# A change to a kernel

A Trainium2 kernel in Tile. Each change is traced through the code before it is run; then its result is given, and at the end why.

## The inputs

From the reference program:

~~~python
D_MODEL = 1024
BATCH = 1
SEQ = 512
DEPTH = 1
D_CONV = D_MODEL // 2
CONV_WIDTH = 31
M_INNER = D_MODEL // 2
M_HEADS = 4
M_HEAD_DIM = M_INNER // M_HEADS
QK_CONV_WIDTH = 4
CHUNK = 64
N_GROUPS = 4
E_PER_GROUP = 8
N_EXPERTS = N_GROUPS * E_PER_GROUP
TOP_K = 2
D_EXPERT = D_MODEL // 2
EXPERT_ROWS = 128
RMS_EPS = 1e-6
LN_EPS = 1e-5
IN_WIDTHS = (D_CONV, D_CONV, M_INNER, M_INNER, M_INNER, M_INNER, M_HEADS, M_HEADS, D_MODEL, D_MODEL)
D_IN = 2 * D_CONV + 4 * M_INNER + 2 * M_HEADS + 2 * D_MODEL
DEPTH_2 = 2
N_A_LAYERS = DEPTH_2 // 2
N_B_LAYERS = DEPTH_2 - N_A_LAYERS
A_HEADS = 8
A_DK = 128
A_DV = 128
A_CONV = 4
A_CHUNK = 64
A_QK = A_HEADS * A_DK
A_V = A_HEADS * A_DV
A_IN = 2 * A_QK + 2 * A_V + 2 * A_HEADS
B_HEADS = 16
B_KV_HEADS = 4
B_GROUP = B_HEADS // B_KV_HEADS
B_DH = 64
B_WINDOW = 128
B_BLOCK = 128
FFN_DIM = 2816
FFN_CONV = 3
EPS = 1e-6
_drawn_inputs = setup_inputs
def setup_inputs(seed=0):
    out = dict(first_inputs(seed))
    for name, value in second_inputs(seed + 1).items():
        if name != "x":
            out[name + "_2"] = value
    return out
def setup_inputs(seed=0):
    import zlib
    import numpy as np
    out = dict(_drawn_inputs(seed))
    spreads = {}
    factors = {'g_norm1': 6.671,
     'conv_dw_b': 5.256,
     'conv_ln_g': 8.0,
     'conv_ln_b': 6.669,
     'qk_conv_b': 7.338,
     'm_norm_g': 8.0,
     'g_norm2': 3.239,
     'b_rg': 8.0,
     'b_re': 8.0,
     'kv_norm_2': 3.631,
     'kv_b_2': 3.668,
     'b_norm_2': 6.147,
     'b_b_q_2': 8.0,
     'b_b_o_2': 9.834,
     'f_conv_b_2': 2.992,
     'b_sinks_2': 7.7}
    for name, (base, spread) in spreads.items():
        noise = np.random.default_rng([zlib.crc32(name.encode()), seed]).standard_normal(out[name].shape)
        drawn = base * np.exp(spread * noise) if base else spread * noise
        out[name] = __import__('jax').numpy.asarray(drawn.astype(out[name].dtype))
    for name, factor in factors.items():
        out[name] = (out[name] * factor).astype(out[name].dtype)
    return out
~~~

## The kernel

This version passes the check below. Parts that the changes do not touch are left out, as marked.

~~~python
from contextlib import ExitStack
import numpy as np
import concourse.bass as bass
import concourse.tile as tile
from concourse import mybir
from concourse.masks import make_identity
F32 = mybir.dt.float32
F32R = mybir.dt.float32r
I32 = mybir.dt.int32
U8 = mybir.dt.uint8
ACTF = mybir.ActivationFunctionType
ALU = mybir.AluOpType
AX = mybir.AxisListType
PSUM = bass.MemoryType.PSUM
DRAM = bass.MemoryType.DRAM
T = 512
NT = 4
D = 1024
KD = 8
EPS = 1e-6
class Net:
    def __init__(self, ctx, tc, a):
        self.ctx, self.tc, self.nc, self.a = ctx, tc, tc.nc, a
        self.pools = {}
        self.n = 0
    def pool(self, name, bufs=1, space=None, ctx=None):
        kw = {} if space is None else {"space": space}
        p = (ctx or self.ctx).enter_context(self.tc.tile_pool(name=name, bufs=bufs, **kw))
        self.pools[name] = p
        return p
    def tl(self, pool, tag, shape, dt=F32, bufs=None):
        self.n += 1
        kw = {} if bufs is None else {"bufs": bufs}
        return self.pools[pool].tile(shape, dt, tag=tag, name=f"{tag}_{self.n}", **kw)
    def act(self, dt=F32, shape=(128, T)):
        return self.tl("act", "act", list(shape), dt)
    def small(self, shape, dt=F32, tag="small"):
        n = 1
        for x in shape[1:]:
            n *= x
        if n >= 64:
            return self.act(dt, shape)
        return self.tl("small", f"{tag}{shape[1:]}{dt}", list(shape), dt)
    def const(self, name, shape, dt=F32):
        return self.pools["cst"].tile(list(shape), dt, name=name, tag=name)
    def setup(self, raw=5, w=3, res=10):
        nc = self.nc
        self.pool("cst", 1)
        self.pool("small", 8)
        self.pool("res", res)
        self.pool("w", w)
        self.pool("raw", raw)
        self.pool("dram", 1, DRAM)
        self.ident = self.const("ident", [128, 128])
# ... lines 55 to 63 left out
    def res(self):
        return self.tl("res", "res", [128, T])
    def mm_ps(self):
        return self.tl("ps", "mm", [128, T], F32, bufs=3)
    def wk_ps(self):
        return self.tl("ps", "wk", [128, T], F32, bufs=self.n_wk)
    def raw(self, src, n):
        t = self.tl("raw", "raw", [128, 2048])
        self.nc.sync.dma_start(out=t[:, :n], in_=src)
        return t
    def split_w(self, src, n):
        hi = self.tl("w", "whi", [128, 1024], F32R)
        lo = self.tl("w", "wlo", [128, 1024], F32R)
        self.split(hi[:, :n], lo[:, :n], src)
        return hi, lo
    def split(self, hi, lo, src):
        self.nc.scalar.copy(out=hi, in_=src)
        self.nc.vector.tensor_tensor(out=lo, in0=src, in1=hi.bitcast(F32), op=ALU.subtract)
    def split_act(self, src, scale=None):
        hi, lo = self.act(F32R), self.act(F32R)
        if scale is None:
            self.split(hi, lo, src)
        else:
            self.nc.scalar.activation(out=hi, in_=src, func=ACTF.Copy, scale=scale)
            self.nc.vector.scalar_tensor_tensor(
                out=lo, in0=src, scalar=scale, in1=hi.bitcast(F32), op0=ALU.mult, op1=ALU.subtract)
        return hi, lo
    def dense(self, p, w, x, first=True, last=True, off=0):
        for _ in self.dense_steps(p, w, x, first, last, off):
            pass
    def dense_steps(self, p, w, x, first=True, last=True, off=0):
        wh, wl = w
        n = len(x)
        mm = self.nc.tensor.matmul
        for k, (xh, xl) in enumerate(x):
            s = slice(off + k * 128, off + (k + 1) * 128)
            mm(out=p, lhsT=wh[:, s], rhs=xh, start=first and k == 0, stop=False)
            yield
            mm(out=p, lhsT=wh[:, s], rhs=xl, start=False, stop=False)
            yield
            mm(out=p, lhsT=wl[:, s], rhs=xh, start=False, stop=last and k == n - 1)
            yield
    def rsqrt_cols(self, x, n, scale, eps):
        y = self.small([128, n], tag="rsqrt")
        for _ in self.rsqrt_steps(y, x, n, scale, eps):
            pass
        return y
# ... lines 111 to 131 left out
    def colsums(self, p, src, first=True, last=True, c0=0):
        for i in range(NT):
            self.nc.tensor.matmul(out=p[:, c0 + i:c0 + i + 1], lhsT=src[:, i * 128:(i + 1) * 128], rhs=self.ones,
                                  start=first and i == 0, stop=last and i == NT - 1)
# ... lines 136 to 150 left out
    def bcast_cols(self, r):
        p = self.wk_ps()
        for i in range(NT):
            self.nc.tensor.matmul(out=p[:, i * 128:(i + 1) * 128], lhsT=r[:, i:i + 1].to_broadcast([128, 128]),
                                  rhs=self.ident, start=True, stop=True)
        return p
    def bcast_sb(self, r):
        pb = self.bcast_cols(r)
        rb = self.act()
        self.nc.scalar.copy(out=rb, in_=pb)
        return rb
    def rms(self, hs, eps=EPS, direct=False):
        p = self.wk_ps()
        self.sumsq(p, hs, direct=direct)
        r = self.rsqrt_cols(p[:, :NT], NT, 1.0 / D, eps)
        return r, self.bcast_sb(r)
    def narrow(self, src, n, x):
        nc = self.nc
        mm = nc.tensor.matmul
        w = self.raw(src, KD * n)
        wc = self.tl("w", "whi", [128, 1024], F32R)[:, :KD * 2 * n].rearrange("p (k c) -> p k c", k=KD)
        wr = w[:, :KD * n].rearrange("p (k c) -> p k c", k=KD)
        self.split(wc[:, :, :n], wc[:, :, n:], wr)
# ... lines 174 to 197 left out
    def ffn(self, hs, gain, w_up, taps, bias, w_down):
# ... lines 199 to 201 left out
        NP = 22
        for half in range(2):
            av = []
            for i in range(half * 11, half * 11 + 11):
                w = self.raw(w_up(i), 2048)
                ys = []
                for j in range(2):
# ... lines 209 to 221 left out
            for m in range(KD):
                w = self.raw(w_down(half, m), 1408)
                p = self.mm_ps()
                for k0, k1 in ((0, 6), (6, 11)):
# ... lines 226 to 231 left out
        return hs
def merge(*gens, fill=None):
    lists = [(g, n) for g, n in gens if g is not None]
    m = len(lists)
    if fill is not None:
        lists.append(fill)
    done = [0] * len(lists)
    alive = [True] * len(lists)
# ... lines 240 to 246 left out
class Delta:
    def delta_consts(self):
        nc = self.nc
        t, c, x, lo, up = (self.act(I32, (128, 128)) for _ in range(5))
        nc.gpsimd.iota(t, pattern=[[0, 128]], base=0, channel_multiplier=1)
        nc.gpsimd.iota(c, pattern=[[1, 128]], base=0, channel_multiplier=0)
        nc.vector.tensor_tensor(out=x, in0=t, in1=c, op=ALU.bitwise_xor)
        nc.vector.tensor_tensor(out=lo, in0=t, in1=c, op=ALU.is_gt)
        nc.vector.tensor_tensor(out=up, in0=c, in1=t, op=ALU.is_gt)
        self.masks = self.const("masks", [128, 14, 64], U8)
        for l in range(7):
            y = self.act(I32, (128, 128))
            nc.vector.tensor_scalar(out=y, in0=x, scalar1=l, scalar2=None, op0=ALU.logical_shift_right)
            for j, m in enumerate((lo, up)):
                b = lambda t: t.rearrange("p (g e c) -> p g e c", e=2, c=1 << l)[:, :, j, :]
                nc.vector.scalar_tensor_tensor(out=self.masks[:, 2 * l + j].rearrange("p (g c) -> p g c", c=1 << l),
                                               in0=b(y), scalar=1.0, in1=b(m), op0=ALU.is_equal, op1=ALU.mult)
    def rows(self, name, p, n):
        nc = self.nc
        t = self.pools["act"].tile([40, T], F32R, tag=name, name=name, bufs=1)
        nc.gpsimd.memset(t.bitcast(F32), 0.0)
        nc.scalar.copy(out=t[0:n], in_=p[0:n])
        nc.vector.tensor_tensor(out=t[32:32 + n], in0=p[0:n], in1=t[0:n].bitcast(F32), op=ALU.subtract)
        return t
    def row_bcast(self, p, rows, h):
        self.nc.tensor.matmul(out=p, lhsT=self.pick[:, h:h + 1].to_broadcast([40, 128]), rhs=rows, start=True, stop=True)
    def delta(self, x2, gf, x, sums, w_gate16, w_head, taps, dtB, alogB, onorm, w_out):
# ... lines 274 to 279 left out
        ot = [None] * 8
        st = [{} for _ in range(8)]
        raws = {}
        qkv = lambda h: self.dl_proj(st[h], h, w_head, raws)
        ba = self.small([128, NT, 16])
        nc.vector.tensor_tensor(out=ba, in0=p[:, :64].rearrange("p (n c) -> p n c", n=NT),
                                in1=r.unsqueeze(2).to_broadcast([128, NT, 16]), op=ALU.mult)
        G = {}
# ... lines 288 to 321 left out
        on = []
        fill = self.dl_gates(w_head, ot, on)
        pre = lambda h: self.dl_pre(st[h], h)
        merge((qkv(1), 3), (pre(0), 2))
        for s in range(9):
            merge((qkv(s + 2) if s < 6 else None, 3), (pre(s + 1) if s < 7 else None, 2),
                  (self.dl_inv(st[s]) if s < 8 else None, 8), (self.dl_scan(st[s - 1], s - 1, ot) if s else None, 5),
                  fill=(fill, 4) if s > 5 else None)
        new = []
        todo = []
        def finish():
            k, p, wp = todo.pop(0)
            self.dense(p, wp, on[7:], first=False, off=7 * 128)
            t, h = self.act(), self.res()
            nc.vector.scalar_tensor_tensor(out=t, in0=x2[k], scalar=gf[:, k:k + 1], in1=rb1, op0=ALU.mult, op1=ALU.mult)
            nc.vector.tensor_tensor(out=h, in0=p, in1=t, op=ALU.add)
            new.append(h)
        while len(on) < 7:
            next(fill)
        for k in range(KD):
            if k % 2 == 0:
                w = self.raw(w_out(k // 2), 2048)
            p, wp = self.mm_ps(), self.split_w(w[:, (k % 2) * 1024:(k % 2) * 1024 + 1024], 1024)
            self.dense(p, wp, on[:7], last=False)
            todo.append((k, p, wp))
            if k == 2:
                for _ in fill:
                    pass
            if k > 1:
# ... lines 351 to 381 left out
    def dl_tile(self, w):
        nc = self.nc
        wp = self.split_w(w, 1024)
        p = self.mm_ps()
        self.dense(p, wp, self.dl_x)
        z = self.act()
        nc.vector.tensor_tensor(out=z, in0=p, in1=self.dl_rb, op=ALU.mult)
        return z
    def dl_proj(self, s, h, w_head, raws):
        nc = self.nc
        w = self.raw(w_head(h), 2048)
        for t, n in enumerate("qkv"):
            if n == "v":
                if h % 2 == 0:
                    raws["v"] = self.raw(w_head(8 + h // 2), 2048)
                w, e = raws["v"], h % 2
            else:
# ... lines 399 to 406 left out
    def dl_gates(self, w_head, ot, on):
        nc = self.nc
        for h in range(8):
            if h % 2 == 0:
                w = self.raw(w_head(12 + h // 2), 2048)
            z = self.dl_tile(w[:, (h % 2) * 1024:(h % 2) * 1024 + 1024])
            g = self.act()
# ... lines 414 to 424 left out
    def dl_pre(self, s, h):
# ... lines 426 to 432 left out
            sq = self.act()
            nc.scalar.activation(out=sq, in_=t, func=ACTF.Square)
            for n in range(NT):
                c = j * NT + n
                mm(out=p[:, c:c + 1], lhsT=bl(sq, n), rhs=self.ones, start=c == 0, stop=c == 2 * NT - 1)
        rs = self.rsqrt_cols(p[:, :8], 8, 1.0, EPS)
        rq = self.small([128, NT], tag="rq")
        nc.vector.tensor_scalar(out=rq, in0=rs[:, 0:4], scalar1=128.0 ** -0.5, scalar2=None, op0=ALU.mult)
        s["rq"] = rq
        rk = rs[:, 4:8]
        fe, fd = self.small([128, NT]), self.small([128, NT])
        nc.vector.scalar_tensor_tensor(out=fe, in0=rk, scalar=-1.0, in1=col("egc"), op0=ALU.mult, op1=ALU.mult)
        nc.vector.tensor_tensor(out=fd, in0=rk, in1=col("ek"), op=ALU.mult)
        pk = self.wk_ps()
        for n in range(NT):
            nc.tensor.transpose(out=bl(pk, n), in_=bl(s["k"], n), identity=self.ident)
        kn, kbe, kd = self.act(), self.act(), self.act()
        for o, f in ((kn, rk), (kbe, fe), (kd, fd)):
            nc.vector.tensor_tensor(out=b3(o), in0=b3(pk), in1=f.unsqueeze(2).to_broadcast([128, NT, 128]), op=ALU.mult)
        s["kd"] = kd
        pk2 = self.wk_ps()
        for n in range(NT):
            nc.tensor.transpose(out=bl(pk2, n), in_=bl(kn, n), identity=self.ident)
        kT = self.act()
        nc.scalar.copy(out=kT, in_=pk2)
        yield
        pb = self.wk_ps()
        self.row_bcast(pb, self.gc_rows, h)
        dt = self.act()
        for n in range(NT):
            nc.vector.tensor_scalar(out=bl(dt, n), in0=bl(pb, n), scalar1=G["gc"][:, n, h:h + 1], scalar2=0.0,
                                    op0=ALU.subtract, op1=ALU.min)
        nc.scalar.activation(out=dt, in_=dt, func=ACTF.Exp)
        DT = self.act()
        nc.gpsimd.affine_select(out=b3(DT), in_=b3(dt), pattern=[[0, NT], [1, 128]], compare_op=ALU.is_ge, fill=0.0,
                                base=0, channel_multiplier=-1)
        eg = self.act()
        nc.scalar.activation(out=eg, in_=pb, func=ACTF.Exp)
        qd = self.act()
        nc.vector.tensor_tensor(out=qd, in0=s["q"], in1=eg, op=ALU.mult)
        s["qd"] = qd
        pv = self.wk_ps()
        for n in range(NT):
            nc.tensor.transpose(out=bl(pv, n), in_=bl(s["v"], n), identity=self.ident)
        vt = self.act()
        nc.scalar.copy(out=vt, in_=pv)
        s["vt"] = vt
        pG = self.wk_ps()
        for n in range(NT):
            mm(out=bl(pG, n), lhsT=bl(kT, n), rhs=bl(kT, n), start=True, stop=True)
        NTt = self.act()
        for n in range(NT):
            nc.vector.scalar_tensor_tensor(out=bl(NTt, n), in0=bl(pG, n), scalar=G["nbeta"][:, n, h:h + 1],
                                           in1=bl(DT, n), op0=ALU.mult, op1=ALU.mult)
        pA = self.wk_ps()
        for n in range(NT):
            mm(out=bl(pA, n), lhsT=bl(kT, n), rhs=bl(s["q"], n), start=True, stop=True)
        aT = self.act()
        nc.vector.tensor_tensor(out=aT, in0=pA, in1=DT, op=ALU.mult)
        s["aT"] = aT
        s["N"], s["kbe"] = NTt, kbe
        yield
    def dl_inv(self, s):
        nc = self.nc
        mm = nc.tensor.matmul
        b3 = lambda t: t.rearrange("p (n c) -> p n c", n=NT)
        bl = lambda t, n: t[:, n * 128:n * 128 + 128]
        NTt, kbe = s["N"], s["kbe"]
        Tm, Um, Y = self.act(), self.act(), self.act()
        for t in (Tm, Um):
            nc.gpsimd.tensor_copy(out=b3(t), in_=self.ident.unsqueeze(1).to_broadcast([128, NT, 128]))
        nc.gpsimd.memset(Y, 0.0)
        half = lambda t, l, j: t.rearrange("p (n g e c) -> p n g e c", n=NT, e=2, c=1 << l)[:, :, :, j, :]
        c4 = lambda p, l: p[:, :256].rearrange("p (n g c) -> p n g c", n=NT, c=1 << l)
        def put(t, l, j, p):
            m = self.masks[:, 2 * l + j].rearrange("p (g c) -> p g c", c=1 << l)
            nc.vector.copy_predicated(out=half(t, l, j), mask=m.unsqueeze(1).to_broadcast([128, NT, 64 >> l, 1 << l]),
                                      data=p)
        pY = self.wk_ps()
        for n in range(NT):
            nc.tensor.transpose(out=bl(pY, n), in_=bl(NTt, n), identity=self.ident)
        put(Tm, 0, 0, half(pY, 0, 0))
        put(Um, 0, 1, half(NTt, 0, 1))
        yield
        for l in range(1, 7):
            q = lambda p, n: p[:, n * 64:n * 64 + 64]
            pY = self.wk_ps()
            for n in range(NT):
                mm(out=q(pY, n), lhsT=bl(NTt, n), rhs=half(Tm, l, 0)[:, n], start=True, stop=True)
            nc.scalar.copy(out=half(Y, l, 0), in_=c4(pY, l))
            if l < 6:
                pT = self.wk_ps()
                for n in range(NT):
                    mm(out=q(pT, n), lhsT=bl(Um, n), rhs=half(Y, l, 0)[:, n], start=True, stop=True)
                put(Tm, l, 0, c4(pT, l))
                pU = self.wk_ps()
                for n in range(NT):
                    nc.tensor.transpose(out=bl(pU, n), in_=bl(Tm, n), identity=self.ident)
                put(Um, l, 1, half(pU, l, 1))
            else:
                pU = self.wk_ps()
                for n in range(NT):
                    mm(out=q(pU, n), lhsT=bl(Y, n), rhs=half(Um, l, 1)[:, n], start=True, stop=True)
                put(Um, l, 1, c4(pU, l))
            yield
        pc = self.wk_ps()
        for n in range(NT):
            mm(out=bl(pc, n), lhsT=bl(kbe, n), rhs=bl(Um, n), start=True, stop=True)
        kc = self.act()
        nc.scalar.copy(out=kc, in_=pc)
        s["kc"], s["U"] = kc, Um
        yield
    def dl_scan(self, s, h, ot):
        nc, G = self.nc, self.G
        mm = nc.tensor.matmul
        b3 = lambda t: t.rearrange("p (n c) -> p n c", n=NT)
        bl = lambda t, n: t[:, n * 128:n * 128 + 128]
        po = self.tl("ps", "po", [128, T], F32, bufs=1)
        S = None
        for n in range(NT):
            pv = self.wk_ps()
            mm(out=pv[:, :128], lhsT=bl(s["U"], n), rhs=bl(s["vt"], n), start=True, stop=n == 0)
            if n:
                mm(out=pv[:, :128], lhsT=bl(s["kc"], n), rhs=S, start=False, stop=True)
            vn = self.tl("small", "s128", [128, 128], F32, bufs=6)
            nc.vector.tensor_scalar(out=vn, in0=pv[:, :128], scalar1=G["beta"][:, n, h:h + 1], scalar2=None, op0=ALU.mult)
            if n:
                mm(out=bl(po, n), lhsT=bl(s["qd"], n), rhs=S, start=True, stop=False)
            mm(out=bl(po, n), lhsT=bl(s["aT"], n), rhs=vn, start=n == 0, stop=True)
            if n < NT - 1:
                pS = pv[:, 128:256]
                mm(out=pS, lhsT=bl(s["kd"], n), rhs=vn, start=True, stop=True)
                S2 = self.tl("small", "s128", [128, 128], F32, bufs=6)
                if n:
                    nc.vector.scalar_tensor_tensor(out=S2, in0=S, scalar=G["egl"][:, n, h:h + 1], in1=pS,
                                                   op0=ALU.mult, op1=ALU.add)
                else:
                    nc.vector.tensor_copy(out=S2, in_=pS)
                S = S2
            yield
        ss = self.small([128, NT])
        for n in range(NT):
            j = self.tl("small", "s128", [128, 128], F32, bufs=6)
            nc.scalar.activation(out=j, in_=bl(po, n), func=ACTF.Square, accum_out=ss[:, n:n + 1])
        t, t2 = self.small([128, NT]), self.small([128, NT])
        nc.vector.tensor_tensor(out=t, in0=ss, in1=s["rq"], op=ALU.mult)
        nc.vector.tensor_tensor(out=t2, in0=t, in1=s["rq"], op=ALU.mult)
        ro = self.rsqrt_cols(t2, NT, 1.0 / 128, EPS)
        f = self.small([128, NT])
        nc.vector.tensor_tensor(out=f, in0=ro, in1=s["rq"], op=ALU.mult)
        o = self.act()
        nc.vector.tensor_tensor(out=b3(o), in0=b3(po), in1=f.unsqueeze(2).to_broadcast([128, NT, 128]), op=ALU.mult)
        ot[h] = o
        yield
NB = 16
FILL = 3 * [(6, 5, 5)] + 8 * [(4, 4, 4)] + 4 * [(3, 3, 3)] + 4 * [(2, 2, 1)]
class Attn:
    def attn_consts(self):
        nc = self.nc
        d = self.const("distM", [128, 256])
        nc.gpsimd.iota(d, pattern=[[-1, 256]], base=128, channel_multiplier=1,
                       allow_small_or_imprecise_dtypes=True)
        nc.gpsimd.affine_select(out=d, in_=d, pattern=[[-1, 256]], compare_op=ALU.is_ge, fill=1e30,
                                base=128, channel_multiplier=1)
        nc.gpsimd.affine_select(out=d, in_=d, pattern=[[1, 256]], compare_op=ALU.is_ge, fill=1e30,
                                base=-1, channel_multiplier=-1)
        self.distM = d
        self.qscale = self.const("qscale", [128, KD])
        self.nslope = self.const("nslope", [128, 16])
        for h in range(16):
            slope = 2.0 ** (-(h + 1) / 2)
            nc.gpsimd.memset(self.nslope[:, h:h + 1], -slope)
            o = 64 * (h % 2)
            nc.gpsimd.memset(self.qscale[o:o + 64, h // 2:h // 2 + 1], 0.125 / slope)
    def attn(self, hs, g_kv, g_q, w_k, b_k, w_v, bvB, w_q, b_q, sinkB, w_o, b_o):
        nc = self.nc
        mm = nc.tensor.matmul
        xq = [self.split_act(hs[k], g_q[:, k:k + 1]) for k in range(KD)]
        r, rb = self.rms(hs)
        bq = self.small([128, KD])
        nc.vector.tensor_tensor(out=bq, in0=b_q, in1=self.qscale, op=ALU.mult)
        nsink = self.small([128, 16])
        nc.vector.tensor_scalar(out=nsink, in0=sinkB, scalar1=-1.0, scalar2=None, op0=ALU.mult)
        qs, oT, new, held, raws = {}, [], [], {}, {}
        def weights(src, m):
            if m % 2 == 0:
                raws[0] = self.raw(src(m // 2), 2048)
            return self.split_w(raws[0][:, (m % 2) * 1024:(m % 2) * 1024 + 1024], 1024)
        def prep(kind, m):
            if kind < 2:
                return weights(w_q if kind == 0 else w_o, m)
        def turn(kind, m, wp):
            if kind == 0:
                p = self.mm_ps()
                steps = self.dense_steps(p, wp, xq)
                for _ in range(23):
                    next(steps)
                    yield
                for _ in steps:
                    pass
                z = self.act()
                nc.vector.tensor_tensor(out=z, in0=p, in1=rb, op=ALU.mult)
                nc.scalar.activation(out=z, in_=z, func=ACTF.Identity, scale=self.qscale[:, m:m + 1], bias=bq[:, m:m + 1])
                for o in range(2):
                    q = qs[2 * m + o] = self.act(F32R)
                    h, l = (slice(64 * e, 64 * e + 64) for e in (o, 1 - o))
                    nc.scalar.copy(out=q[h], in_=z[h])
                    nc.vector.tensor_tensor(out=q[l], in0=z[h], in1=q[h].bitcast(F32), op=ALU.subtract)
                yield
            elif kind == 1:
                held[m] = self.mm_ps(), wp
                yield from self.dense_steps(held[m][0], wp, oT[:4], last=False)
            else:
                yield from self.dense_steps(*held[m], oT[4:6], first=False, last=False, off=512)
        def turns(units):
            w = prep(*units[0])
            for i, u in enumerate(units):
                w2 = prep(*units[i + 1]) if i + 1 < len(units) else None
                yield from turn(*u, w)
                w = w2
        def fill(n):
            for _ in range(n):
                next(work, None)
        work = turns([(0, m) for m in range(KD)] + [(1, m) for m in range(3)] + [(2, m) for m in range(3)])
        fill(48)
        kk, zk = [None] * 4, []
        w = self.raw(w_k, 2048)
        wk = self.split_w(w[:, :1024], 1024)
        x = [self.split_act(hs[k], g_kv[:, k:k + 1]) for k in range(KD)]
        for j in range(2):
            if j:
                wk = self.split_w(w[:, 1024:], 1024)
            p = self.mm_ps()
            self.dense(p, wk, x)
            z = self.act()
            nc.vector.tensor_tensor(out=z, in0=p, in1=rb, op=ALU.mult)
            zk.append(z)
            nc.scalar.activation(out=z, in_=z, func=ACTF.Identity, bias=b_k[:, j:j + 1])
        w = self.raw(w_v, 2048)
        wv = [self.split_w(w[:, j * 1024:(j + 1) * 1024], 1024) for j in range(2)]
        vt = []
        for i in range(NT):
            p = self.mm_ps()
            for k in range(KD):
                xh, xl = x[k]
                wh, wl = wv[k // 4]
                ws = slice((k % 4) * 256, (k % 4) * 256 + 256)
                ts = slice(i * 128, i * 128 + 128)
                mm(out=p[:, :256], lhsT=xh[:, ts], rhs=wh[:, ws], start=k == 0, stop=False)
                mm(out=p[:, :256], lhsT=xh[:, ts], rhs=wl[:, ws], start=False, stop=False)
                mm(out=p[:, :256], lhsT=xl[:, ts], rhs=wh[:, ws], start=False, stop=k == KD - 1)
            if i % 2 == 0:
                v2 = self.act()
            v = v2[:, (i % 2) * 256:(i % 2) * 256 + 256]
            nc.vector.scalar_tensor_tensor(out=v, in0=p[:, :256], scalar=r[:, i:i + 1], in1=bvB,
                                           op0=ALU.mult, op1=ALU.add)
            vt.append(v)
        for j, z in enumerate(zk):
            for e in range(2):
                hi, lo = kk[2 * j + e] = self.act(F32R), self.act(F32R)
                f = slice(64 * e, 64 * e + 64)
                for o in (e, 1 - e):
                    nc.scalar.copy(out=hi[64 * o:64 * o + 64], in_=z[f])
                    nc.vector.tensor_tensor(out=lo[64 * o:64 * o + 64], in0=z[f], in1=hi[f].bitcast(F32), op=ALU.subtract)
        with self.tc.manual_schedule(engines={mybir.EngineType.PE}):
            st = {}
            for i in range(NB + 3):
                if i < NB:
                    g, n = divmod(i, NT)
                    if n == 0:
                        oT += [(self.act(F32R), self.act(F32R)) for _ in range(2)]
                    st[i] = dict(g=g, n=n)
                    self.attn_scores(st[i], [qs[4 * g + h] for h in range(4)], kk[g], nsink, sinkB)
                fill(FILL[i][0])
                if 0 <= i - 1 < NB:
                    self.attn_turn(st[i - 1])
                fill(FILL[i][1])
                if 0 <= i - 2 < NB:
                    self.attn_values(st[i - 2], vt)
                fill(FILL[i][2])
                if 0 <= i - 3:
                    self.attn_out(st.pop(i - 3), oT)
            for _ in work:
                pass
        for m in range(KD):
            if m in held:
                p, wp = held[m]
                self.dense(p, wp, oT[6:], first=False, off=768)
            else:
                wp = weights(w_o, m)
                p = self.mm_ps()
                self.dense(p, wp, oT)
            h = self.res()
            nc.vector.scalar_tensor_tensor(out=h, in0=p, scalar=b_o[:, m:m + 1], in1=hs[m], op0=ALU.add, op1=ALU.add)
            new.append(h)
        return new
    def attn_scores(self, s, qs, kk, nsink, sinkB):
        nc = self.nc
        g, n = s["g"], s["n"]
        nk = 256 if n else 128
        k0 = (n - 1) * 128 if n else 0
        dm = self.distM[:, 256 - nk:]
        qt = slice(n * 128, n * 128 + 128)
        mx = self.small([128, 4])
        ss = s["s"] = []
        col = [slice(j * 256, j * 256 + nk) for j in range(2)]
        ps = []
        for o in range(2):
            p = self.wk_ps()
            for j in range(2):
                for e in range(2):
                    nc.tensor.matmul(out=p[:, col[j]], lhsT=qs[2 * j + o][:, qt], rhs=kk[e][:, k0:k0 + nk],
                                     start=e == 0, stop=e == 1)
            ps.append(p)
        for o in range(2):
            t = self.act()
            for j in range(2):
                h = 2 * j + o
                nc.vector.tensor_tensor_reduce(out=t[:, col[j]], in0=ps[o][:, col[j]], in1=dm, scale=1.0, scalar=-3e38,
                                               op0=ALU.subtract, op1=ALU.max, accum_out=mx[:, h:h + 1])
            ss.append(t)
        hsl = slice(4 * g, 4 * g + 4)
        nm = self.small([128, 4])
        nc.vector.tensor_tensor(out=mx, in0=mx, in1=self.nslope[:, hsl], op=ALU.mult)
        nc.vector.tensor_tensor(out=nm, in0=mx, in1=nsink[:, hsl], op=ALU.min)
        es = self.small([128, 4])
        nc.vector.tensor_tensor(out=es, in0=nm, in1=sinkB[:, hsl], op=ALU.add)
        den = self.small([128, 4])
        for o in range(2):
            for j in range(2):
                h = 2 * j + o
                nc.scalar.activation(out=ss[o][:, col[j]], in_=ss[o][:, col[j]], func=ACTF.Exp,
                                     scale=2.0 ** (-(4 * g + h + 1) / 2), bias=nm[:, h:h + 1], accum_out=den[:, h:h + 1])
        nc.scalar.activation(out=es, in_=es, func=ACTF.Exp)
        nc.vector.tensor_tensor(out=den, in0=den, in1=es, op=ALU.add)
        s["rd"] = self.small([128, 4])
        nc.vector.reciprocal(out=s["rd"], in_=den)
    def attn_turn(self, s):
        nc = self.nc
        nb = 2 if s["n"] else 1
        pts = s["p"] = []
        for j in range(2):
            pt = self.wk_ps()
            t = self.act()
            for o in range(2):
                for b in range(nb):
                    c = slice(o * 256 + b * 128, o * 256 + b * 128 + 128)
                    nc.tensor.transpose(out=pt[:, c], in_=s["s"][j][:, c], identity=self.ident)
            v = lambda x: x if nb == 2 else x.rearrange("p (o k) -> p o k", o=2)[:, :, :128]
            if j == 0:
                nc.vector.tensor_copy(out=v(t), in_=v(pt))
            else:
                nc.scalar.copy(out=v(t), in_=v(pt))
            pts.append(t)
    def attn_values(self, s, vt):
        nc = self.nc
        g, n = s["g"], s["n"]
        nb = 2 if n else 1
        po = self.wk_ps()
        for hh in range(4):
            for b in range(nb):
                c = slice((hh // 2) * 256 + b * 128, (hh // 2) * 256 + b * 128 + 128)
                nc.tensor.matmul(out=po[:, hh * 64:hh * 64 + 64], lhsT=s["p"][hh % 2][:, c],
                                 rhs=vt[n - nb + 1 + b][:, g * 64:g * 64 + 64], start=b == 0, stop=b == nb - 1)
        s["o"] = self.act()
        nc.vector.tensor_tensor(out=s["o"][:, :256].rearrange("p (h d) -> p h d", h=4),
                                in0=po[:, :256].rearrange("p (h d) -> p h d", h=4),
                                in1=s["rd"].unsqueeze(2).to_broadcast([128, 4, 64]), op=ALU.mult)
    def attn_out(self, s, oT):
        n = s["n"]
        qt = slice(n * 128, n * 128 + 128)
        pq = self.wk_ps()
        for j in range(2):
            self.nc.tensor.transpose(out=pq[:, j * 128:j * 128 + 128], in_=s["o"][:, j * 128:j * 128 + 128],
                                     identity=self.ident)
        for j in range(2):
            hi, lo = oT[2 * s["g"] + j]
            self.split(hi[:, qt], lo[:, qt], pq[:, j * 128:j * 128 + 128])
def chain(*gens):
    for g in gens:
        yield from g
class Mixer:
    def ada_step(self, acc, w, cs, k):
        nc = self.nc
        if k == 0:
            nc.vector.tensor_scalar(out=acc, in0=w, scalar1=cs[:, k:k + 1], scalar2=None, op0=ALU.mult)
        else:
            nc.vector.scalar_tensor_tensor(out=acc, in0=w, scalar=cs[:, k:k + 1], in1=acc, op0=ALU.mult, op1=ALU.add)
    def ada_sum(self, accs):
        p = self.wk_ps()
        for j, t in enumerate(accs):
            self.nc.tensor.matmul(out=p[:, j:j + 1], lhsT=t, rhs=self.ones, start=True, stop=True)
        return p
    def ada_put(self, mod, p, b_ada, c, n):
        self.nc.vector.tensor_tensor(out=mod[:, c:c + n], in0=p[:, :n], in1=b_ada[:, c:c + n], op=ALU.add)
    def ada_part(self, w_ada, parts, cs, b_ada, mod):
        for i in parts:
            acc = self.tl("ada", "acc", [128, 1024], F32, 1)
            for k in range(KD):
                w = self.tl("ada", "ada", [128, 1024])
                self.nc.sync.dma_start(out=w, in_=w_ada(i, k // 2)[:, (k % 2) * 1024:(k % 2) * 1024 + 1024])
                self.ada_step(acc, w, cs, k)
                yield
            p = self.ada_sum([acc[:, j * 128:j * 128 + 128] for j in range(8)])
            self.ada_put(mod, p, b_ada, i * 8, 8)
            yield
    def ada_first(self, w_ada, cs, b_ada, mod, g_norm1, g1, xs, ts):
        nc = self.nc
        p = self.wk_ps()
        self.sumsq(p, xs, direct=True)
        r = self.small([128, NT], tag="r")
        norm = self.rsqrt_steps(r, p[:, :NT], NT, 1.0 / D, EPS)
        acc = self.tl("ada", "acc", [128, 1024], F32, 1)
        for k in range(KD):
            if k % 2 == 0:
                w = self.raw(w_ada(1, k // 2), 2048)
            self.ada_step(acc, w[:, (k % 2) * 1024:(k % 2) * 1024 + 1024], cs, k)
            if k > 1:
                next(norm, None)
                next(norm, None)
        for _ in norm:
            pass
        rb = self.bcast_sb(r)
        p1 = self.ada_sum([acc[:, j * 128:j * 128 + 128] for j in range(8)])
        p0 = self.wk_ps()
        for q in range(2):
            w = self.raw(w_ada(0, q), 2048)
            for k in range(4 * q, 4 * q + 4):
                for j in range(4):
                    c = (k % 4) * T + j * 128
                    nc.tensor.matmul(out=p0[:, j:j + 1], lhsT=w[:, c:c + 128], rhs=cs[:, k:k + 1],
                                     start=k == 0 and j == 0, stop=k == KD - 1 and j == 3)
        acc = self.act()
        for k in range(KD):
            t = self.act()
            nc.vector.tensor_tensor(out=t, in0=xs[k], in1=rb, op=ALU.mult)
            ts.append(t)
# ... lines 870 to 873 left out
            if k % 4 == 0:
                w = self.raw(w_ada(0, 2 + k // 4), 2048)
            self.ada_step(acc, w[:, (k % 4) * T:(k % 4 + 1) * T], cs, k)
        p2 = self.ada_sum([acc[:, j * 128:j * 128 + 128] for j in range(4)])
        self.ada_put(mod, p0, b_ada, 0, 4)
        self.ada_put(mod, p2, b_ada, 4, 4)
    def halved(self, name, t):
        o = self.const(name, t.shape)
        self.nc.vector.tensor_scalar(out=o, in0=t, scalar1=0.5, scalar2=None, op0=ALU.mult)
        return o
    def glu_conv(self, wab, x, taps, bias, us):
        nc = self.nc
        for i in range(4):
            w = self.raw(wab(i), 2048)
            zs = []
            for e in range(2):
# ... lines 890 to 979 left out
    def ml_proj(self, s, h, w_kqv, x, taps, bias):
        nc = self.nc
        for j in range(2):
            n = 2 - j
            w = self.raw(w_kqv(h, j), n * 1024)
            for e in range(n):
                wp = self.split_w(w[:, e * 1024:(e + 1) * 1024], 1024)
# ... lines 987 to 1005 left out
    def ml_head(self, s, h, g, out):
# ... lines 1007 to 1012 left out
        for n in range(NT):
            uc = self.ml_u[:, n, h:h + 1]
            wt = self.act()
            d = self.tl("small", "s128", [128, 128], F32, bufs=6)
            nc.scalar.activation(out=d, in_=bl(pM, n), func=ACTF.Relu, bias=self.ml_nu[:, n, h:h + 1])
            e = self.tl("small", "s128", [128, 128], F32, bufs=6)
            nc.scalar.activation(out=e, in_=d, func=ACTF.Exp, scale=-1.0)
            nc.gpsimd.affine_select(out=bl(wt, n), in_=e, pattern=[[1, 128]], compare_op=ALU.is_ge, fill=0.0,
                                    base=0, channel_multiplier=-1)
            if n < 3:
# ... lines 1023 to 1026 left out
            P = self.act()
# ... lines 1028 to 1043 left out
        nc.vector.reciprocal(out=r, in_=mx)
        st = self.small([128, NT, 6])
        ag = self.small([128, NT, 2])
        for n in range(NT):
            nc.vector.bn_stats(out=st[:, n, :], in_=bl(po, n))
            nc.vector.bn_aggr(out=ag[:, n, :], in_=st[:, n, :])
        r2, vr = self.small([128, NT]), self.small([128, NT])
        nc.vector.tensor_tensor(out=r2, in0=r, in1=r, op=ALU.mult)
# ... lines 1052 to 1067 left out
    def sig_tiles(self, ws, x, n, out):
        nc = self.nc
        for i in range(n // 2):
            w = self.raw(ws(i), 2048)
            for e in range(2):
                wp = self.split_w(w[:, e * 1024:(e + 1) * 1024], 1024)
                p = self.mm_ps()
                self.dense(p, wp, x)
                s = self.act()
                nc.scalar.activation(out=s, in_=p, func=ACTF.Tanh, scale=0.5)
                out.append(s)
                yield
    def mixer(self, c):
# ... lines 1081 to 1087 left out
        SP, DVE = mybir.EngineType.SP, mybir.EngineType.DVE
# ... lines 1089 to 1103 left out
        ys, ya, hm, so, sga, sgb = [], [], [None] * 4, [], [], []
        st = [{} for _ in range(4)]
        self.ml_gates(c["w_if"], x, c["b_if"])
        self.delta_consts()
        conv = self.long_conv(us, dw, c["dw_b"], ys)
        proj = [self.ml_proj(st[h], h, c["w_kqv"], x, c["qk_w"], c["qk_b"]) for h in range(4)]
        head = [self.ml_head(st[h], h, mg, hm) for h in range(4)]
        merge((chain(*proj), 12), (ada(3), 9), fill=(conv, 9))
        dense = chain(self.sig_tiles(c["w_o"], x, 4, so), self.sig_tiles(c["w_ga"], x, 8, sga),
                      self.sig_tiles(c["w_gb"], x, 8, sgb))
# ... lines 1114 to 1123 left out
        for f in range(KD):
            for _ in range(2):
                next(late, None)
            w = self.raw(c["w_ab"](f), 1024)
            wp = self.split_w(w[:, :1024], 1024)
            pa, pb = self.mm_ps(), self.mm_ps()
# ... lines 1130 to 1144 left out
        for f in range(KD):
            next(late, None)
            if f % 2 == 0:
                w = self.raw(c["w_out"](f // 2), 2048)
            wp = self.split_w(w[:, (f % 2) * 1024:(f % 2) * 1024 + 1024], 1024)
            p = self.mm_ps()
# ... lines 1151 to 1156 left out
NE = 32
R = 84
GR = 3
BIG = 1024.0
FAR = 4096.0
class Moe:
    def moe_prep(self):
        nc = self.nc
        c = {}
        for name, n, pattern, base, ch in (("rev", NE, [[-1, NE]], NE, 0), ("slot", R, [[1, R]], -int(BIG), 0),
                                           ("tokv", NT, [[-256, NT]], int(FAR), -2)):
            c[name] = self.const(name, [128, n])
            nc.gpsimd.iota(c[name], pattern=pattern, base=base, channel_multiplier=ch, allow_small_or_imprecise_dtypes=True)
        self.rev, self.slot, self.tokv = c["rev"], c["slot"], c["tokv"]
        self.yd = self.pools["dram"].tile([2 * T, D], F32, name="yd")
        self.qd = self.pools["dram"].tile([128, NE * 8], F32, name="qd")
        self.od = self.pools["dram"].tile([128, 16], F32, name="od")
# ... lines 1174 to 1205 left out
        def scaled(k):
            t, h = self.act(), self.act()
            nc.vector.tensor_tensor(out=t, in0=x1[k], in1=rb, op=ALU.mult)
            nc.scalar.activation(out=h, in_=t, func=ACTF.Identity, scale=self.gg2[:, k:k + 1], bias=self.sh2[:, k:k + 1])
            hs.append(h)
# ... lines 1211 to 1237 left out
    def router(self, r, out):
# ... lines 1239 to 1246 left out
        G, E = L[:, :, 0:4], L[:, :, 4:36]
# ... lines 1248 to 1264 left out
        OH, C = self.small([128, NT, NE]), self.small([128, NT + 1, NE])
# ... lines 1266 to 1285 left out
    def router_rest(self, G, gm, m0, m1, oh, pp):
# ... lines 1287 to 1302 left out
        V = []
        pp3 = pp[:, :128].rearrange("p (n e) -> p n e", n=NT)
        pr = self.tl("ps", "gu", [128, T], F32, bufs=4)
        for j in range(2):
            t, q, v, s = self.small([128, NT, NE]), self.small([128, NT]), self.small([128, NT, NE]), self.act()
# ... lines 1308 to 1340 left out
    def places(self, s, q):
        self.nc.vector.tensor_tensor(out=s, in0=self.slot.unsqueeze(1).to_broadcast([128, NT, R]),
                                     in1=q.unsqueeze(2).to_broadcast([128, NT, R]), op=ALU.is_equal)
    def ex_rows(self, hT, qs, xs):
        nc = self.nc
        n = len(qs)
        s = self.tl("y", "s", [128, NT, GR * R], F32R)
        for i, q in enumerate(qs):
            self.places(s[:, :, i * R:(i + 1) * R], q)
        for k in range(KD):
            p = self.tl("ps", "xg", [128, T], F32, bufs=2)
            for e in range(2):
                for i in range(NT):
# ... lines 1354 to 1360 left out
    def three(self, outs, l, w, first, last):
        (lh, ll), (wh, wl) = l, w
        for p, (x, y) in enumerate(((lh, wh), (lh, wl), (ll, wh))):
            for i, o in enumerate(outs):
                self.nc.tensor.matmul(out=o[:R], lhsT=x, rhs=y[:, i * T:(i + 1) * T], start=first and p == 0,
                                      stop=last and p == 2)
    def ex_up(self, xs, w_gu, side=lambda q: None):
        nc = self.nc
        pg = self.tl("ps", "gu", [128, T], F32, bufs=4)
        pu = self.tl("ps", "gu", [128, T], F32, bufs=4)
        for q in range(4):
            w = self.raw(w_gu(q), 2048)
            for j in range(2):
                k = 2 * q + j
# ... lines 1375 to 1382 left out
    def ex_turn(self, a):
        nc = self.nc
        p = self.tl("ps", "xg", [128, T], F32, bufs=2)
        for k in range(4):
            nc.tensor.transpose(out=p[:, k * R:(k + 1) * R], in_=a[:R, k * 128:k * 128 + 128], identity=self.ident[:R, :R])
        ah, al = self.act(F32R), self.act(F32R)
        self.split(ah[:, :4 * R], al[:, :4 * R], p[:, :4 * R])
        return ah, al
    def ex_down(self, a, w_dn, rows):
        nc = self.nc
        ah, al = a
        ys = [self.tl("ps", "py", [128, T], F32, bufs=2) for _ in range(2)]
        for q in range(2):
            w = self.raw(w_dn(q), 2048)
            for j in range(2):
                k = 2 * q + j
                wp = self.split_w(w[:, j * 1024:(j + 1) * 1024], 1024)
                self.three(ys, (ah[:, k * R:(k + 1) * R], al[:, k * R:(k + 1) * R]), wp, k == 0, k == 3)
        y = self.tl("y", "y", [128, D])
        for i in range(2):
            nc.scalar.copy(out=y[:R, i * T:(i + 1) * T], in_=ys[i][:R])
# ... lines 1404 to 1412 left out
        def side(q):
            nonlocal t
            next(rows, None)
            if q == 1 and a is not None:
                t = self.ex_turn(a)
# ... lines 1418 to 1431 left out
    def moe_more(self, hT, w_gu, w_dn):
# ... lines 1433 to 1435 left out
        with tc.For_i(0, n) as i:
# ... lines 1437 to 1442 left out
            for s in self.ex_rows(hT, [q], x):
                pass
            p = self.tl("ps", "gu", [128, T], F32, bufs=4)
            for t in range(NT):
                nc.tensor.matmul(out=p[:R, 0:1], lhsT=s[:, t, :R].bitcast(F32), rhs=qv[:, 4 + t:5 + t],
# ... lines 1448 to 1467 left out
        def first(j):
            for i in range(NT):
                a, b = ys[j, i, 0], ys[j, i, 1]
                nc.scalar.activation(out=a, in_=a, func=ACTF.Copy, scale=self.wt[:, i, 0:1])
                nc.vector.scalar_tensor_tensor(out=b, in0=b, scalar=self.wt[:, i, 1:2], in1=a, op0=ALU.mult, op1=ALU.add)
        def second(k):
            p = self.mm_ps() if k % 2 else self.wk_ps()
            for i in range(NT):
                c = (k % 4) * 128
                nc.tensor.transpose(out=p[:, i * 128:i * 128 + 128], in_=ys[k // 4, i, 1][:, c:c + 128], identity=self.ident)
            t = self.res()
            nc.vector.scalar_tensor_tensor(out=t, in0=p, scalar=mod[:, 40 + k:41 + k], in1=x1[k], op0=ALU.mult,
                                           op1=ALU.add)
            x2.append(t)
        def third(k):
            x.append(self.split_act(x2[k], gg[:, k:k + 1]))
            sq = self.act()
            nc.scalar.activation(out=sq, in_=x2[k], func=ACTF.Square)
            for i in range(NT):
                nc.tensor.matmul(out=sums[:, 2 * i:2 * i + 2], lhsT=sq[:, i * 128:i * 128 + 128], rhs=g2[:, k],
                                 start=k + i == 0, stop=k == KD - 1 and i == NT - 1)
# ... lines 1489 to 1498 left out
    def two_norms(self, sums):
        nc = self.nc
        sv = sums[:, :8].rearrange("p (n c) -> p c n", c=2)
        v = self.small([128, 2, NT])
        t = self.small([128, NT])
        nc.vector.tensor_scalar(out=v[:, 0], in0=sv[:, 0], scalar1=1.0 / D, scalar2=EPS, op0=ALU.mult, op1=ALU.add)
        nc.vector.tensor_scalar(out=t, in0=v[:, 0], scalar1=EPS, scalar2=None, op0=ALU.mult)
        nc.vector.scalar_tensor_tensor(out=v[:, 1], in0=sv[:, 1], scalar=1.0 / D, in1=t, op0=ALU.mult, op1=ALU.add)
        rr = self.rsqrt_cols(v.rearrange("p c n -> p (c n)"), 8, 1.0, 0.0)
        return rr[:, 0:4], rr[:, 4:8]
VEC = [("c", 8), ("b_ada", 48), ("g_norm1", 8), ("g_norm2", 8), ("g_final", 8), ("dw_b", 4), ("ln_g", 4), ("ln_b", 4),
# ... lines 1510 to 1512 left out
ROW = [("b_if", 8), ("b_r", 36), ("dt", 8), ("alog", 8), ("sink", 16), ("b_v", 256)]
def views(t, spec):
    out, o = {}, 0
    for name, n in spec:
        out[name] = t[:, o:o + n]
        o += n
    return out
# ... lines 1520 to 1527 left out
        def load_consts():
            nc.sync.dma_start(out=vec[:, 64:], in_=a["vec"][:, 64:])
            nc.sync.dma_start(out=row, in_=a["row"].to_broadcast([128, nr]))
# ... lines 1531 to 1589 left out
    def tiles(w):
        k, n = w.shape
        return w.reshape(k // 128, 128, n // 128, 128).transpose(2, 1, 0, 3).reshape(n // 128, 128, k)
    def pairs(t):
        return t.reshape(len(t) // 2, 2, 128, -1).transpose(0, 2, 1, 3).reshape(len(t) // 2, 128, -1)
# ... lines 1595 to 1631 left out
def kernel(**inputs):
# ... lines 1633 to 1636 left out
    for name, x in host_layout({k: np.asarray(v) for k, v in inputs.items()}).items():
        arrays[f"in_{name}_dram"] = x
        args[name] = nc.dram_tensor(f"in_{name}_dram", x.shape, mybir.dt.from_np(x.dtype), kind="ExternalInput").ap()
    args["out"] = nc.dram_tensor("out_0_dram", (KD, 128, T), F32, kind="ExternalOutput").ap()
# ... lines 1641 to 1645 left out
~~~

## The check

Each version is built for the chip and then run in the instruction-level simulator with its race detector on. The run must end, and the outputs must be finite and agree with the reference within bounds. A version can fail by a data race, a semaphore race, a deadlock, NaN or inf, wrong values, a read of memory that it has not written, or a refusal by the build. The simulator fills memory that was never written with NaN and refuses most reads of bytes that still belong to an earlier tile. Tile gives a tile its slot at its first write; tiles of one tag take their slots in the order in which the code first writes them, while other ready work may be reordered; a deadlock over slots is found when the kernel is built. The race detector takes semaphore waits and drains, with what follows from them, as order. Queue order serves between TensorE's matmuls and transposes, except in the row-tile case below; on another engine it does not order a compute instruction's write after an earlier compute instruction's read, whatever the distance. It also counts as data races, when nothing orders them, two engines on one PSUM bank and 32-partition quadrant, reads included; two matmuls from different row tiles of one tiling mode into one bank and quadrant; and two Pool instructions in which different Q7 cores both read or both write the same 16 partitions, the cores being counted from each operand's start partition. A wait on an engine's compute instruction covers its earlier compute instructions. Most reads of SBUF or PSUM bytes last written under another tensor's name are refused, padding included.

## Change 1, to the kernel above

~~~diff
--- before.py
+++ after.py
@@ -585,7 +585,8 @@
         ot[h] = o
         yield
 NB = 16
-FILL = 3 * [(6, 5, 5)] + 8 * [(4, 4, 4)] + 4 * [(3, 3, 3)] + 4 * [(2, 2, 1)]
+LAG = (2, 3, 4)
+FILL = 3 * [(6, 5, 5)] + 9 * [(4, 4, 4)] + 4 * [(3, 3, 3)] + 4 * [(1, 1, 1)]
 class Attn:
     def attn_consts(self):
         nc = self.nc
@@ -688,15 +689,16 @@
                                            op0=ALU.mult, op1=ALU.add)
             vt.append(v)
         for j, z in enumerate(zk):
+            kt = self.tl("raw", "raw", [128, 2048], F32R)
             for e in range(2):
-                hi, lo = kk[2 * j + e] = self.act(F32R), self.act(F32R)
+                hi, lo = kk[2 * j + e] = kt[:, e * 1024:e * 1024 + 512], kt[:, e * 1024 + 512:e * 1024 + 1024]
                 f = slice(64 * e, 64 * e + 64)
                 for o in (e, 1 - e):
                     nc.scalar.copy(out=hi[64 * o:64 * o + 64], in_=z[f])
                     nc.vector.tensor_tensor(out=lo[64 * o:64 * o + 64], in0=z[f], in1=hi[f].bitcast(F32), op=ALU.subtract)
         with self.tc.manual_schedule(engines={mybir.EngineType.PE}):
             st = {}
-            for i in range(NB + 3):
+            for i in range(NB + LAG[2]):
                 if i < NB:
                     g, n = divmod(i, NT)
                     if n == 0:
@@ -704,14 +706,14 @@
                     st[i] = dict(g=g, n=n)
                     self.attn_scores(st[i], [qs[4 * g + h] for h in range(4)], kk[g], nsink, sinkB)
                 fill(FILL[i][0])
-                if 0 <= i - 1 < NB:
-                    self.attn_turn(st[i - 1])
+                if 0 <= i - LAG[0] < NB:
+                    self.attn_turn(st[i - LAG[0]])
                 fill(FILL[i][1])
-                if 0 <= i - 2 < NB:
-                    self.attn_values(st[i - 2], vt)
+                if 0 <= i - LAG[1] < NB:
+                    self.attn_values(st[i - LAG[1]], vt)
                 fill(FILL[i][2])
-                if 0 <= i - 3:
-                    self.attn_out(st.pop(i - 3), oT)
+                if 0 <= i - LAG[2]:
+                    self.attn_out(st.pop(i - LAG[2]), oT)
             for _ in work:
                 pass
         for m in range(KD):
~~~

### Trace

1. The hunks in order.
 - Hunk 1 adds `LAG = (2, 3, 4)` and changes `FILL`: 9 middle entries instead of 8, and last entries `(1, 1, 1)` instead of `(2, 2, 1)`.
 - Hunk 2 moves the four hi/lo pairs of `kk` from eight `act` tiles of [128, 512] into two F32R tiles `kt` of [128, 2048], tag `raw` in pool `raw`. It also sets the loop bound to `NB + LAG[2]`, which is 20.
 - Hunk 3 puts `attn_turn` 2 blocks behind the scores, `attn_values` 3 behind and `attn_out` 4 behind; these were 1, 2 and 3.
 - No semaphore is written by hand.

2. Length of `FILL`: 3 + 9 + 4 + 4 = 20, and the loop runs i = 0..19, so `FILL[i]` stays in range. `attn_out` pops block i - 4: block 0 at i = 4, block 15 at i = 19. No `st` entry is popped before `attn_values` uses it, since values come at lag 3.

3. The `kt` slices. For e = 0, hi is columns 0:512 and lo is 512:1024; for e = 1, hi is 1024:1536 and lo is 1536:2048. They are disjoint and fill the 2048 columns.
 - Each pair is written on both partition halves by `for o in (e, 1 - e)`: `hi[64 * o:64 * o + 64]` by ScalarE and `lo[...]` by VectorE.
 - `lo` reads `hi[f]`, which is the o = e write and comes first. All 128 partitions of hi and lo are written, under the name `kt`, before `attn_scores` reads `kk[e][:, k0:k0 + nk]`.
 - `z[f]` and `hi[f]` start on the same partition, 64e, so the two SBUF inputs share a start quadrant.
 - F32R is 4 bytes, the same size as F32, so the raw slot size is unchanged.

4. Can the raw tag starve? Its first writes run: w_q pair 0, w_q pair 1, w_k, w_v, kt0, kt1, then the later w_q and w_o pairs. The default is `raw=5`; the actual argument of `setup` is in an omitted caller. With five slots, kt1 takes pair 0's slot, whose `split_w` readers belong to turns 0 and 1, already emitted by `fill(48)`. Afterwards two slots hold `kt` and three serve weights, of which one or two are live at a time. No cycle is visible.

5. Small tag [128, 4], 8 buffers: each block takes mx, nm, es, den and rd. When scores(i) is emitted, rd of i-1, i-2 and i-3 are still live, because values(i-3) comes later in the iteration. That gives 3 + 5 = 8 slots, exactly the bound. mx, nm, es and den of older blocks are released within their own block. With a free pool this fits, with nothing spare.

6. `act` and PSUM. The longer lag holds one more block of `s["s"]` (two tiles) before its turn; the turn-to-values and values-to-out distances remain one iteration. Eight `act` tiles are freed by hunk 2, so pressure falls. Each `wk` tile is still consumed inside its own helper. The sizes `n_wk` and `act` bufs are in omitted lines; the printed change lowers the demand on `act`.

7. How many steps does `work` hold?
 - A kind 0 turn yields 23 times, then finishes matmul 24 and the q split and yields once: 24. Eight turns make 192.
 - A kind 1 turn is `dense_steps(held[m][0], wp, oT[:4], last=False)`: 4 pairs times 3 matmuls, 12 yields.
 - A kind 2 turn has 6.
 - The total is 192 + 36 + 18 = 246.
 - `fill(48)` before the loop finishes q turns 0 and 1, which is what group 0 needs.

8. Are `qs` ready for each group? i = 0..2 run 16 steps each, i = 3..11 run 12 each.
 - Before i = 4: 48 + 48 + 12 = 108, and group 1 needs 96.
 - Before i = 8: 48 + 48 + 60 = 156, and 144 is needed.
 - Before i = 12: 48 + 48 + 108 = 204, and 192 is needed.
 - All `qs[4 * g + h]` exist.

9. Do the kind 1 steps find `oT[:4]` written? Before i = 11 the count is 48 + 48 + 8 * 12 = 192, so step 193, the first kind 1 matmul, falls in the first fill of i = 11.
 - `FILL[11]` is index 3 + 8, the ninth middle entry, (4, 4, 4).
 - Its fills run steps 193-196, 197-200 and 201-204.
 - Pair k uses three steps: k = 0 is 193-195, k = 1 is 196-198, k = 2 is 199-201, k = 3 is 202-204.
 - Thus the whole first kind 1 turn, including the reads of `oT[2]` and `oT[3]`, is emitted during i = 11.

10. Who writes `oT[2]` and `oT[3]`? `attn_out` writes `hi, lo = oT[2 * s["g"] + j]`, columns `qt` of block n, so group 1 (blocks 4..7) writes them in quarters. At lag 4, blocks 4, 5 and 6 are written at i = 8, 9 and 10.
 - Block 7, columns 384:512, is written at i = 11, by `self.attn_out(st.pop(i - LAG[2]), oT)` after all three fills.
 - The matmul takes `rhs=xh`, all 512 columns. Step 199 therefore reads columns 384:512 of `oT[2]` hi in program order before anyone has written them under that name; steps 200-204 do likewise.

11. Could another order rescue this? `manual_schedule(engines={mybir.EngineType.PE})` wraps the loop, and in any case Tile's dependencies follow program order: a read before the write becomes a write-after-read, so the write waits for the reads. The block 7 split also depends on a PE transpose emitted after step 204. The read cannot come late.

12. A check against the passing constants. With lag 3, block 7 left `attn_out` at the end of i = 10, and the count then was 48 + 48 + 8 * 12 = 192. Kind 1 began at i = 11, just after the last write. The change delays the writes one iteration but also inserts a 12-step middle entry, so 12 kind 1 steps slip ahead of that write.

13. The rest of the chain.
 - Kind 1 turns 1 and 2 run in i = 12 and later, after block 7.
 - Steps 205-228 are those turns; i = 12..14 give 27 steps, reaching 231, so kind 2 begins with step 229 in i = 14.
 - Kind 2 reads `oT[4:6]`, group 2, whose block 11 is written at i = 15. Steps 229-231 read `oT[4]` columns 384:512 at i = 14, also too early.
 - `held` keeps three `mm` tiles, as its bufs=3 allows.

14. Forecast. The fault on every schedule is step 199's matmul over `oT[2]`, with its last 128 columns unwritten. These lie in a reused or fresh `act` slot, so the simulator either refuses bytes of an earlier tile or meets never-written memory. A slot deadlock from unseen pool sizes is only a possibility. The expected first failure is a read of memory that was not written.

Verdict before the run: it reads memory that it has not written, or goes out of bounds (chance of passing: 3 in 100).

### Result

The version read memory that it had not written, or went out of bounds.

~~~text
RuntimeError: Attempt to read data for sbuf tensor act_4081_17604 (id: 3332) accessed memory that's potentially conflicting with
  - act_4042_17451 (line 34, 
~~~

## Trying a fix

Step 10 found it: `act_4081_17604` is likely `oT[2]`, its last 128 columns unwritten and still holding bytes of the earlier `act_4042_17451`; the rest is cut. Step 13 finds the same slip for `oT[4]`. The repair must cap `work` at 192 steps through i = 11 and 228 through i = 15.

~~~diff
--- before.py
+++ after.py
@@ -587,5 +587,5 @@
 NB = 16
 LAG = (2, 3, 4)
-FILL = 3 * [(6, 5, 5)] + 9 * [(4, 4, 4)] + 4 * [(3, 3, 3)] + 4 * [(1, 1, 1)]
+FILL = 12 * [(4, 4, 4)] + 4 * [(3, 3, 3)] + 4 * [(1, 1, 1)]
 class Attn:
     def attn_consts(self):
~~~

After `fill(48)`, twelve entries of 12 give 96, 144 and 192 steps before i = 4, 8 and 12, exactly what the scores need. Kind 1 starts at i = 12, after block 7; kind 2 starts at i = 16, after block 11. The final drain takes the remaining 6 steps. The 16 tiles of `xq` live one iteration longer, so unseen `act` space and the full [128, 4] tag are the remaining risks, both modest because the failing version built. Chance of passing: 88 in 100.

The patched version passed the check.

The run confirms that the new `FILL` passes with all three lags and the `kt` tiles kept; the patched version was not run on a chip. It cures both early reads and gives up the 16-step entries of i = 0..2. The cause's "must cap `work` at 192 steps" is too strict: steps 193 to 198 read `oT[0]` and `oT[1]`, so 198 would do. The forecast's "full [128, 4] tag" is false: six of eight buffers.

## Why change 1 failed

A full-width `rhs` needs every column block of its tile written before the matmul in program order. The checker's rule against reading another tile's bytes decides it, as the message shows. The message does not name `oT[2]`; the order of the code does: its slot was given at block 4's write, and its last 128 columns were not yet written at step 199.

The kernel before had lag 3: block 7 was written at i = 10, before step 193.

A chip would be harmed: `held[0]` sums products of stale columns, and the code never redoes them.

The trace in hindsight. The forecast of the failure was right, and steps 9 and 10 decided it. Step 5 is false in "3 + 5 = 8 slots, exactly the bound": `mx` is last read for `nm`, before `es` and `den` are written, so the block's own peak is three tiles, giving 3 + 3 = 6. Step 13's second fault is real; at step 229 block 10 is unwritten as well, so columns 256:512 of `oT[4]` are missing. The patched version lacks it: step 229 comes at i = 16, after block 11's write at i = 15. Steps 4 and 6 rested on left-out pool sizes; the result shows the build got past slot deadlock.

To carry over. When a software pipeline's lag grows while filler work is handed out by a step table, recount for each output tile where the first filler step that reads it falls, and see that the columns which that step reads are all written earlier in program order. Within one iteration the order of the calls decides.
